# A change to a kernel

A Trainium2 kernel in raw Bass. Each change is traced through the code before it is run; then its result is given, and at the end why.

## The inputs

From the reference program:

~~~python
D_MODEL = 1024
BATCH = 1
SEQ = 256
DEPTH = 2
DA_HEADS = 4
DA_HEAD_DIM = 64
DA_V_DIM = 2 * DA_HEAD_DIM
ROPE_THETA = 500000.0
ROPE_ROT_DIM = DA_HEAD_DIM // 4
Q_BLOCK = 128
RET_HEADS = 4
RET_QK_DIM = 64
RET_V_DIM = 2 * RET_QK_DIM
RET_CHUNK = 128
RET_ROPE_THETA = 10000.0
DA_Q_W = DA_HEADS * 2 * DA_HEAD_DIM
DA_K_W = DA_HEADS * 2 * DA_HEAD_DIM
DA_V_W = DA_HEADS * DA_V_DIM
RET_Q_W = RET_HEADS * RET_QK_DIM
RET_K_W = RET_HEADS * RET_QK_DIM
RET_V_W = RET_HEADS * RET_V_DIM
RET_G_W = RET_V_W
GATE_W = 2 * D_MODEL
IN_W = DA_Q_W + DA_K_W + DA_V_W + RET_Q_W + RET_K_W + RET_V_W + RET_G_W + GATE_W
D_FF = 2816
N_EXPERTS = 8
TOP_K = 2
N_DENSE = (DEPTH + 1) // 2
N_MOE = DEPTH // 2
EPS = 1e-6
kernel_name = "hybrid_diffattn_retention_gated_moe"
_drawn_inputs = setup_inputs
def setup_inputs(seed: int = 0) -> dict:
    key = jax.random.key(seed)
    ks = jax.random.split(key, 24)
    f32 = jnp.float32
    def nrm(k, shape, fan_in):
        return jax.random.normal(k, shape, f32) * (fan_in ** -0.5)
    def gain(k, shape):
        return 1.0 + 0.05 * jax.random.normal(k, shape, f32)
    x = jax.random.normal(ks[0], (BATCH, SEQ, D_MODEL), f32)
    positions = jnp.broadcast_to(jnp.arange(SEQ, dtype=jnp.int32)[None, :], (BATCH, SEQ))
    return {
        "x": x,
        "positions": positions,
        "attn_norm": gain(ks[1], (DEPTH, D_MODEL)),
        "w_in": nrm(ks[2], (DEPTH, D_MODEL, IN_W), D_MODEL),
        "da_q_norm": gain(ks[3], (DEPTH, DA_HEAD_DIM)),
        "da_k_norm": gain(ks[4], (DEPTH, DA_HEAD_DIM)),
        "lam_q1": 0.1 * jax.random.normal(ks[5], (DEPTH, DA_HEAD_DIM), f32),
        "lam_k1": 0.1 * jax.random.normal(ks[6], (DEPTH, DA_HEAD_DIM), f32),
        "lam_q2": 0.1 * jax.random.normal(ks[7], (DEPTH, DA_HEAD_DIM), f32),
        "lam_k2": 0.1 * jax.random.normal(ks[8], (DEPTH, DA_HEAD_DIM), f32),
        "da_subln": gain(ks[9], (DEPTH, DA_V_DIM)),
        "w_proj_da": nrm(ks[10], (DEPTH, DA_V_W, D_MODEL), DA_V_W),
        "w_proj_ret": nrm(ks[11], (DEPTH, RET_V_W, D_MODEL), RET_V_W),
        "w_out": nrm(ks[12], (DEPTH, D_MODEL, D_MODEL), D_MODEL),
        "ffn_norm": gain(ks[13], (DEPTH, D_MODEL)),
        "dense_w1": nrm(ks[14], (N_DENSE, D_MODEL, D_FF), D_MODEL),
        "dense_w3": nrm(ks[15], (N_DENSE, D_MODEL, D_FF), D_MODEL),
        "dense_w2": nrm(ks[16], (N_DENSE, D_FF, D_MODEL), D_FF),
        "w_router": nrm(ks[17], (N_MOE, D_MODEL, N_EXPERTS), D_MODEL),
        "moe_w1": nrm(ks[18], (N_MOE, N_EXPERTS, D_MODEL, D_FF), D_MODEL),
        "moe_w3": nrm(ks[19], (N_MOE, N_EXPERTS, D_MODEL, D_FF), D_MODEL),
        "moe_w2": nrm(ks[20], (N_MOE, N_EXPERTS, D_FF, D_MODEL), D_FF),
    }
def setup_inputs(seed=0):
    import zlib
    import numpy as np
    out = dict(_drawn_inputs(seed))
    spreads = {}
    factors = {}
    for name, (base, spread) in spreads.items():
        noise = np.random.default_rng([zlib.crc32(name.encode()), seed]).standard_normal(out[name].shape)
        drawn = base * np.exp(spread * noise) if base else spread * noise
        out[name] = __import__('jax').numpy.asarray(drawn.astype(out[name].dtype))
    for name, factor in factors.items():
        out[name] = (out[name] * factor).astype(out[name].dtype)
    return out
~~~

## The kernel

This version passes the check below. Parts that the changes do not touch are left out, as marked.

~~~python
import math
from contextlib import ExitStack
import numpy as np
import concourse.bass as bass
from concourse import mybir
F32 = mybir.dt.float32
F32R = mybir.dt.float32r
I32 = mybir.dt.int32
U32 = mybir.dt.uint32
ALU = mybir.AluOpType
ACT = mybir.ActivationFunctionType
AX = mybir.AxisListType
P = 128
SEQ = 256
TT = SEQ // P
D = 1024
KC = D // P
# ... lines 18 to 23 left out
FF = 2816
FC = FF // P
E = 8
# ... lines 27 to 32 left out
UNIT = 2048
RAW, SPLIT = 6, 3
SLICES = FF // 256
IN_GROUPS = IN_W // 512
MIX_UNITS = 2 * IN_GROUPS + 4 + 4
FFN_UNITS = 2 * SLICES + FC // 2
WIDE = FF // 512
PIECES = WIDE + 1
MIX_BASE = [0, MIX_UNITS + FFN_UNITS]
DENSE_BASE = MIX_UNITS
MOE_BASE = MIX_BASE[1] + MIX_UNITS
OVER_BASE = MOE_BASE + E * FFN_UNITS
FEW = 64
SMALL = (2, 4, 6, 7)
BY_COUNT = {1: 0, 2: 6, 3: 1, 4: 5, 5: 2, 6: 4, 7: 3}
# ... lines 48 to 54 stand in the diff
def moe_orders():
    chain = [load for p in CHAIN for load in loads_of(p)]
    few = [load for p in SMALL for load in loads_of(p)]
    n_chain, n_few = (sum(count for _, _, count in loads) for loads in (chain, few))
    loaded, taken, done, n = [], [], 0, 0
# ... lines 60 to 72 left out
LOADS, TAKEN = moe_orders()
# ... lines 74 to 85 left out
Y_ZERO = E * P
# ... lines 87 to 89 left out
ZQK, ZV, ZR, ZRV, ZG = 0, 2048, 3072, 4096, 5120
SGA, SGB = 6144, 8192
# ... lines 92 to 95 left out
    at, out = 0, {}
# ... lines 97 to 126 left out
def build(nc, x, boot_d, positions, units_d, pairs_d, lasts_d, zeros_d, cols_d, rows_d, out):
    ctx = ExitStack()
    with ctx:
        def sb(name, shape, dt=F32):
            return ctx.enter_context(nc.sbuf_tensor(name, shape, dt))
        def sem(name):
            return ctx.enter_context(nc.semaphore(name))
# ... lines 134 to 146 left out
        sel = over("sel", 2 * TT * P)
        few_at = place[0]
        selT = over("selT", 2 * TT * P)
# ... lines 150 to 156 left out
        few_gT = over("few_gT", FC * FEW)[:, :].rearrange("p (c n) -> p c n", c=FC)
# ... lines 158 to 174 left out
        raw = sb("raw", [P, RAW, UNIT])
        wh_at = (nc.sbuf_base + 31) // 32 * 32
        wh = sb("wh", [P, SPLIT, UNIT], F32R)
        y_back_rows = nc.alloc_sbuf_tensor_at("y_back_rows", [P, D], F32, offset=wh_at)
        wl = sb("wl", [P, SPLIT, UNIT], F32R)
# ... lines 180 to 182 left out
        ys = nc.alloc_sbuf_tensor_at("ys", [P, TT, D], F32, offset=xt_at + 4 * 2 * KC * P)
# ... lines 184 to 191 left out
        y_d = nc.dram_tensor("y_rows", (Y_ZERO + 1, D), F32, kind="Internal").ap()
# ... lines 193 to 196 left out
        ident, mask, iota, before, fold, freq, g_sub, g_qk_t = (
            col(n) for n in ("ident", "mask", "iota", "before", "fold", "freq", "g_sub", "g_qk_t"))
# ... lines 199 to 237 left out
        comb = sb("comb", [P, TT, E])
# ... lines 239 to 252 left out
        ps = ctx.enter_context(nc.psum_tensor("ps", [P, 8, 512], F32))
# ... lines 254 to 263 left out
        lo_ready = sem("lo_ready")
        unit_used = sem("unit_used")
# ... lines 266 to 314 left out
        g_lo = sem("g_lo")
# ... lines 316 to 329 left out
        table_ready = sem("table_ready")
        sel_ready = sem("sel_ready")
        sel_tile = sem("sel_tile")
        gat = sem("gat")
        gat_hi = sem("gat_hi")
# ... lines 335 to 341 stand in the diff
        order_ready = sem("order_ready")
        y_back = [sem(f"y_back{r}") for r in range(4)]
        few_sig = sem("few_sig")
        few_half = sem("few_half")
        few_ready = sem("few_ready")
        few_tr = sem("few_tr")
        few_hi = sem("few_hi")
        few_lo = sem("few_lo")
        few_y = sem("few_y")
        few_sent = sem("few_sent")
# ... lines 352 to 356 left out
        few_sel_cp = sem("few_sel_cp")
        few_sum = [sem(f"few_sum{n}") for n in range(2)]
# ... lines 359 to 363 left out
        h_add = sem("h_add")
# ... lines 365 to 367 left out
        def l_no(p):
            return CHAIN.index(p) if isinstance(p, int) else p - len(SMALL)
# ... lines 370 to 373 left out
        def gate_places(p, s):
            bank = 6 * ((s + turn(p)) % 2)
            if s < WIDE:
                return ps[:, bank, :], ps[:, bank + 1, :], 512, slice(4 * s, 4 * s + 4)
            return ps[:, bank, 0:256], ps[:, bank, 256:512], 256, slice(4 * s, 4 * s + 2)
        def few_places(p, s):
            if s < WIDE:
                return ps[:, 2, 0:256], ps[:, 3, 0:256], 256
            return ps[:, 2, 0:P], ps[:, 2, P:2 * P], P
        def down_banks(p):
# ... lines 384 to 392 stand in the diff
            return few_no(p) * PIECES + s + 1
        def bank_free(p, s):
            return pieces_done(p, s) - 2 if s >= 2 else pieces_done(p, 0) - 1
        def boot(at, width):
            return boot_d[P * at:P * (at + width)].rearrange("(p n) -> p n", p=P)
        class Units:
# ... lines 399 to 405 left out
            def count(self, j):
                n = self.number(j)
                return self.at(used(n) if n < OVER_BASE else n + 1, self.per)
# ... lines 409 to 411 left out
            def splits(self, j):
                return self.at(self.split_no(j) + 1, self.per)
# ... lines 414 to 418 left out
            def split_slot(self, j):
                return self.split_no(j) % SPLIT
            def in_ring(self, j):
                return self.raw_slots == RAW and self.number(j) >= MOE_BASE
            def raw(self, j):
                n = self.number(j)
                if self.in_ring(j):
                    i, half = LOAD_OF[n]
                    return ring[i % RING][:, half * UNIT:(half + 1) * UNIT]
                return raw[:, n % self.raw_slots, :]
# ... lines 429 to 440 left out
        def load_unit(eng, U, j, of):
            m = U.number(j) - U.raw_slots
            if U.i is not None:
                eng.wait_ge(lo_ready, U.splits(j) - U.raw_slots)
            elif m >= 0:
                eng.wait_ge(lo_ready, SPLIT_NO[m] + 1)
            eng.dma_start(U.raw(j), of).then_inc(landed[U.number(j) % U.raw_slots], 16)
        def last_in(slots):
            return max(n for n in range(MOE_BASE) if n % RAW in slots)
        def load_ring(eng, i, e):
            p, j, count = LOADS[i]
            if i >= RING:
                q, first, n = LOADS[i - RING]
                m = NUMBER[q, first + n - 1]
                eng.wait_ge(*((unit_used, used(m)) if is_whole(m) else (lo_ready, SPLIT_NO[m] + 1)))
# ... lines 456 to 459 left out
            else:
                slots = {0: (0, 1), 2: (2, 3), 3: (4, 5)}[i]
                eng.wait_ge(lo_ready, SPLIT_NO[last_in(slots)] + 1)
            to = ring[i % RING]
            if count == 2:
                eng.dma_start(to, pairs_d[e * (FFN_UNITS // 2) + j // 2]).then_inc(loaded[i % RING], 16)
            else:
                eng.dma_start(to[:, 0:UNIT], lasts_d[e]).then_inc(loaded[i % RING], 16)
# ... lines 468 to 474 left out
        def split_hi(act, U, j):
            act.wait_ge(*U.landed(j))
            v = U.slot_free(j)
            if v is not None:
                act.wait_ge(unit_used, v)
            nc.scalar.activation(wh[:, U.split_slot(j), :], U.raw(j), ACT.Copy).then_inc(hi_ready, 1)
# ... lines 481 to 486 left out
        def split_lo(dve, U, j):
            dve.wait_ge(hi_ready, U.splits(j))
            v = U.slot_free(j)
            if v is not None:
                dve.wait_ge(unit_used, v)
            s = U.split_slot(j)
            nc.vector.tensor_tensor(wl[:, s, :], U.raw(j), wh[:, s, :].bitcast(F32),
                                    ALU.subtract).then_inc(lo_ready, 1)
        def product(o, xh, xl, bh, bl, start, stop):
            nc.tensor.matmul(o, xh, bh, start=start, stop=False)
            nc.tensor.matmul(o, xh, bl, start=False, stop=False)
            return nc.tensor.matmul(o, xl, bh, start=False, stop=stop)
# ... lines 499 to 519 left out
        def gemm_unit(pe, U, j, outs, xT, chunks, start, stop, between=None, first_tile=None):
# ... lines 521 to 524 left out
            if first_tile is not None:
                for o, t in outs:
# ... lines 527 to 530 left out
                    last.then_inc((first_tile, unit_used)[t], 1)
# ... lines 532 to 539 left out
            last.then_inc(unit_used, 1)
        tok = [slice(t * P, (t + 1) * P) for t in range(TT)]
        gT3 = [g[:, :].rearrange("p (c t n) -> p c t n", c=FC, t=TT) for g in (gT_h, gT_l)]
        moe_gT3 = [g[:, :].rearrange("p (c t n) -> p c t n", c=FC, t=1) for g in (moe_gT_h, moe_gT_l)]
# ... lines 544 to 550 left out
        def _(sp):
# ... lines 552 to 555 left out
            for n, (u, at, width) in enumerate(FIRST_PARTS):
                sp.dma_start(raw[:, u, at:at + width], boot(XT_PARTS[-1] + u * UNIT + at, width)).then_inc(first_part[n], 16)
# ... lines 558 to 586 left out
            with sp.If(n_over > 0):
                sp.wait_ge(unit_used, OVER_BASE)
                with sp.Fori(0, n_over) as k:
                    e = sp.value_load(otab[0:1, bass.ds(k + 8, 1)], min_val=0, max_val=E - 1)
                    U = Units(OVER_BASE, k, FFN_UNITS, SPLIT)
                    for u in range(FFN_UNITS):
                        if u < FFN_UNITS - 1:
                            of = pairs_d[e * (FFN_UNITS // 2) + u // 2][:, (u % 2) * UNIT:(u % 2 + 1) * UNIT]
                        else:
                            of = lasts_d[e]
                        load_unit(sp, U, u, of)
            out_v = out[0].rearrange("(t p) d -> p t d", p=P)
            sp.wait_ge(h_add, n_over * 4 + 6)
            sp.dma_start(out_v[:, :, 0:512], h[:, :, 0:512]).then_inc(stored, 16)
            sp.wait_ge(h_add, n_over * 4 + 7)
            sp.dma_start(out_v[:, 0, 512:D], h[:, 0, 512:D]).then_inc(stored, 16)
            sp.wait_ge(stored, 48)
        @block.gpsimd
        def _(pool):
# ... lines 606 to 610 left out
            def root(to, of):
                n_roots[0] += 1
                pool.wait_ge(ms_ready, n_roots[0])
                nc.gpsimd.tensor_tensor(to, of, nhalf[:, 0:of.shape[-1]], ALU.pow).then_inc(rs_ready, 1)
            for l in range(DEPTH):
# ... lines 616 to 637 left out
                if l == 0:
                    for e in range(1, E):
                        pool.dma_start(y_d[e * P:(e + 1) * P, :], zeros_d).then_inc(y_zero, 16)
            pool.wait_ge(unit_used, MIX_BASE[1] + MIX_UNITS)
            pool.dma_start(y_d[Y_ZERO:Y_ZERO + 1, :], zeros_d[0:1, :]).then_inc(y_sent, 16)
            def rows_in(d, n_rows, e):
                return d[0:n_rows, :].rearrange("(e r) d -> e r d", r=P)[e]
            def store_rows(p, e):
                pool.wait_ge(y_cp, 2 * l_no(p) + 2)
                pool.wait_ge(y_sent, 16 + 16 * l_no(p))
                pool.dma_start(rows_in(y_d, Y_ZERO, e), ys[:, 0, :]).then_inc(y_sent, 16)
            def few_store_rows(p, e):
# ... lines 650 to 658 stand in the diff
                           for p in range(1, E)]
            for p, j in IN_USE:
                if j == FFN_UNITS - 1 and p in CHAIN:
                    store_rows(p, order[p])
                elif j == FFN_UNITS - 1 and p != SMALL[-1]:
                    few_store_rows(p, order[p])
            pool.wait_ge(y_sent, 16 + 16 * len(CHAIN))
            pool.wait_ge(few_sent, 32 * (len(SMALL) - 1))
# ... lines 667 to 673 left out
        def _(act):
# ... lines 675 to 706 left out
            def mixers(l):
                U = Units(MIX_BASE[l])
                gain = g_attn[:, l, :]
                if l == 0:
                    first = mx(ZQK, KC)
# ... lines 712 to 735 left out
                def evac(g):
                    act.wait_ge(unit_used, U.count(2 * g + 1))
                    if g == 0:
                        act.wait_ge(rs_ready, ROOTS * l + 1)
                    for t in range(TT):
                        acc = ps[:, 2 * (g % 2) + t, :]
                        if g < 2:
                            to = mx(ZQK + t * 1024 + g * 512, 512)
                        elif g < 6:
                            to = mx((ZR, ZRV, ZG, ZV)[g - 2] + t * 512, 512)
                        else:
                            to = mx((SGA, SGB)[(g - 6) // 2] + t * 1024 + (g % 2) * 512, 512)
# ... lines 748 to 759 left out
                def exps(k):
                    act.wait_ge(nb_ready, 3 * l + k + 1)
                    for c in range(2):
                        for hd in ((0, 1), (2, 3), (0, 1, 2, 3))[k]:
                            t, n = (1, SEQ) if k < 2 else (0, P)
                            bank = (6, 6, 4)[k] + c
# ... lines 766 to 772 left out
                def pd_copy(r):
                    act.wait_ge(pd_tr, 3 * l + r + 1)
                    nc.scalar.activation(pdT[:, r], ps[:, (4, 5, 5)[r], :], ACT.Copy).then_inc(pd_cp, 1)
# ... lines 776 to 784 left out
                def yt(r):
                    act.wait_ge(yt_tr, 4 * l + r + 1)
                    c = 2 * (r % 2)
                    to = YR_h[:, c:c + 2].rearrange("p c t n -> p c (t n)") if r < 2 else two_chunks(0, c)
# ... lines 789 to 846 left out
            def h_copy(r):
                act.wait_ge(xt_tr, 8 + r + 1)
                nc.scalar.activation(XT_f[:, 2 * r:2 * r + 2, :], ps[:, 4 + r, :].rearrange("p (a n) -> p a n", a=2),
                                     ACT.Copy).then_inc(xf_act, 1)
            def half_squares(half, tiles=range(TT)):
                to = mx(ZQK, 2048).rearrange("p (t n) -> p t n", t=TT)
# ... lines 853 to 857 left out
            def dense():
                def sigm(j):
                    act.wait_ge(unit_used, Units(DENSE_BASE).count(2 * j + 1))
# ... lines 861 to 898 left out
            for t in range(TT):
                act.wait_ge(logit, t + 1)
                nc.scalar.activation(lgT[:, tok[t]], ps[:, 2 * t, 0:P], ACT.Copy).then_inc(lgt_cp, 1)
            half_squares(1, (1,))
            def gathered_hi(base):
                for n in range(2):
                    act.wait_ge(gat, base + n + 1)
                    nc.scalar.activation(XT_h[:, 4 * n:4 * n + 4, 0], ps[:, 6 + n, :].rearrange("p (c n) -> p c n", c=4),
                                         ACT.Copy).then_inc(gat_hi, 1)
# ... lines 908 to 910 left out
            def few_rows_whole(p):
                for n in range(2):
                    act.wait_ge(few_rows_tr, few_no(p) + n + 1)
                    nc.scalar.activation(few_X[:, 4 * n:4 * n + 4], ps[:, FEW_ROWS[n], :].rearrange("p (c a n) -> p c a n", c=4, a=2),
                                         ACT.Copy).then_inc(few_rows, 1)
            def rows_hi(p, n):
                act.wait_ge(xr_tr, 2 * (l_no(p) - 1) + n + 1)
                nc.scalar.activation(XT_h[:, 4 * n:4 * n + 4, 0],
                                     ps[:, rows_bank(p) + n, :].rearrange("p (c n) -> p c n", c=4),
                                     ACT.Copy).then_inc(xr_hi, 1)
            def sigm(p, U, j0, s):
                z, _, width, _ = gate_places(p, s)
                act.wait_ge(unit_used, U.count(j0 + 4 * s + 1))
                act.wait_ge(g_half, pieces_done(p, s) - 1)
                nc.scalar.activation(moe_sgm[:, 0:width], z, ACT.Sigmoid).then_inc(sig_done, 1)
            def hi(p, s):
                _, _, width, chunks = gate_places(p, s)
                act.wait_ge(g_tr, pieces_done(p, s))
# ... lines 929 to 931 left out
            def few_sigm(p, U, s):
                z, _, width = few_places(p, s)
                act.wait_ge(unit_used, U.count(4 * s + 1))
                if few_done(p, s) > 1:
                    act.wait_ge(few_half, few_done(p, s) - 1)
                nc.scalar.activation(few_sgm[:, 0:width], z, ACT.Sigmoid).then_inc(few_sig, 1)
            def few_copy(p, s):
                act.wait_ge(few_tr, few_done(p, s))
# ... lines 940 to 945 left out
            def few_unit(p, U, j):
# ... lines 947 to 952 left out
                if u == 0:
                    few_sigm(p, U, WIDE)
                    few_copy(p, WIDE - 1)
                if u == 1:
                    few_copy(p, WIDE)
                if u == 8 and few_no(p) % 2 == 1 and few_no(p) + 1 < len(SMALL):
# ... lines 959 to 972 stand in the diff
                if u < 0 and k == 2:
                    sigm(p, U, 0, s)
                if u < 0 and k == 3 and s >= 1:
                    hi(p, s - 1)
                if u == 0:
                    sigm(p, U, 0, WIDE)
                    hi(p, WIDE - 1)
# ... lines 980 to 985 left out
                if u == 6 and scatter is not None:
                    act.wait_ge(st_tr, scatter)
                    nc.scalar.activation(selT[:, 0:SEQ], ps[:, 6, 0:SEQ], ACT.Copy).then_inc(st_cp, 1)
                then = ahead_of(U, j)
                if then is not None and not (scatter is None and (p, j) == (0, 0)):
                    split_hi(act, *then)
                if u == SLICES - 1:
# ... lines 993 to 999 stand in the diff
            def late_expert(p, U, first, scatter):
                gathered_hi(first)
                for j in range(AHEAD):
                    split_hi(act, U, j)
                for j in range(FFN_UNITS):
                    large_unit(p, U, j, scatter)
# ... lines 1006 to 1019 left out
            act.wait_ge(h_add, n_over * 4 + 8)
            act.dma_start(out[0, P:SEQ, 512:D], h[:, 1, 512:D]).then_inc(stored, 16)
        @block.tensor
        def _(pe):
            def transpose(o, i):
                return nc.tensor.transpose(o, i, ident)
# ... lines 1026 to 1039 left out
            def mixers(l):
# ... lines 1041 to 1058 left out
                def ret_scores(hd):
                    part = slice((hd % 2) * HD, (hd % 2 + 1) * HD)
                    q, k = retT[part, hd // 2], retT[part, 2 + hd // 2]
                    bank = 4 + hd % 2
# ... lines 1063 to 1104 left out
                for n in range(2 * IN_GROUPS):
# ... lines 1106 to 1110 left out
                    outs = [(ps[:, 2 * (g % 2) + t, :], t) for t in range(TT)]
# ... lines 1112 to 1183 left out
                for u in range(4):
# ... lines 1185 to 1187 left out
                    outs = [(ps[:, 2 * n + t, :], t) for t in range(TT)]
# ... lines 1189 to 1191 left out
            def dense():
                U = Units(DENSE_BASE)
                def g_transposes(j):
                    pe.wait_ge(g_ready, j + 1)
                    if j >= 2:
                        pe.wait_ge(g_lo, j - 1)
# ... lines 1198 to 1203 left out
                for j in range(SLICES):
                    if j >= 2:
                        pe.wait_ge(g_ready, j - 1)
                    outs = [(ps[:, 2 * (j % 2) + t, :], t) for t in range(TT)]
# ... lines 1208 to 1217 left out
                for u in range(SLICES - 2):
                    pe.wait_ge(g_lo, u + 1)
# ... lines 1220 to 1222 left out
                pe.wait_ge(g_lo, SLICES)
                pe.wait_ge(lo_ready, U.splits(FFN_UNITS - 1))
                for n in range(2):
                    for u in (SLICES - 2, SLICES - 1):
                        s = U.split_slot(2 * SLICES + u)
                        for a in range(2):
                            b = slice(a * D + n * 512, a * D + (n + 1) * 512)
                            for banks, t in down_outs:
                                last = product(ps[:, banks[n], :], gT3[0][:, 2 * u + a, t], gT3[1][:, 2 * u + a, t],
                                               wh[:, s, b], wl[:, s, b], False, u == SLICES - 1 and a == 1)
                            if n == 1 and u == SLICES - 2 and a == 0:
                                norm_T(2, 0)
                        if n == 1:
# ... lines 1236 to 1254 stand in the diff
                for _ in range(WARM):
                    nc.tensor.matmul(ps[:, 7, 0:P], ones[:, :], ones[:, :], start=True, stop=True)
            warm_up()
            mixers(0)
            dense()
# ... lines 1260 to 1269 left out
            def keep_busy_wide():
                pe.wait_ge(lo_ready, SPLIT_NO[MOE_BASE] + 1)
# ... lines 1272 to 1295 left out
            for t in range(TT):
                pe.wait_ge(lgt_cp, t + 1)
                nc.tensor.matmul(ps[:, 2 * t + 1, 0:E], lgT[:, tok[t]], fold, start=True, stop=True).then_inc(logit, 1)
# ... lines 1299 to 1323 left out
            def gather_rows(p):
                pe.wait_ge(chain_sel, l_no(p))
# ... lines 1326 to 1349 left out
            def g_transposes(p, s):
                width = gate_places(p, s)[2]
                pe.wait_ge(g_ready, pieces_done(p, s))
                pe.wait_ge(g_lo, pieces_done(p, s) - 1)
                for a in range(width // P):
                    last = transpose(ps[:, TURNED, a * P:(a + 1) * P], moe_gbuf[:, a * P:(a + 1) * P])
                last.then_inc(g_tr, 1)
            def scatter(p, b, q, r):
                n, t = divmod(r, 2)
                if r == 0:
                    pe.wait_ge(st_cp, q)
                if t == 0:
                    pe.wait_ge(y_cp, 2 * l_no(p) + n + 1)
# ... lines 1363 to 1384 stand in the diff
                z1, z3, _, _ = gate_places(p, s)
                if k == 0:
                    pe.wait_ge(g_ready, bank_free(p, s))
                if s < WIDE:
                    gemm_unit(pe, U, j0 + j, [((z1, z3)[k // 2], b)], (XT_h, XT_l),
                              range(4 * (k % 2), 4 * (k % 2) + 4), k % 2 == 0, k % 2 == 1)
                else:
                    gemm_unit(pe, U, j0 + j, [(ps[:, 6 * ((s + turn(p)) % 2), :], b)], (XT_h, XT_l),
                              range(4 * k, 4 * k + 4), k == 0, k == 1)
            def large_unit(p, U, j, x_ready, scatter_at=None):
                u = j - 2 * SLICES
                if u < 0:
# ... lines 1397 to 1399 left out
                    if j == 4 and not (isinstance(p, int) and p == 0):
                        pe.wait_ge(y_cp, 2 * l_no(p))
# ... lines 1402 to 1405 left out
                if u == 2 and scatter_at is None and p != CHAIN[-1]:
                    gather_rows(CHAIN[l_no(p) + 1])
                if u == 5 and scatter_at is not None:
                    sel_transposes(p, 0, None)
                if scatter_at is not None and u >= SLICES - 2:
# ... lines 1411 to 1418 stand in the diff
                pe.wait_ge(few_ready, few_done(p, s))
                if few_done(p, s) > 1:
                    pe.wait_ge(few_lo, few_done(p, s) - 1)
                for a in range(few_places(p, s)[2] // P):
                    last = transpose(ps[:, FEW_TURNED, a * P:(a + 1) * P], few_gbuf[:, a * P:(a + 1) * P])
                last.then_inc(few_tr, 1)
            def few_halves(o, x, of, start, stop):
                for half in range(2):
                    at = slice(half * FEW, (half + 1) * FEW)
                    last = nc.tensor.matmul(o[at], x, of[half], start=start, stop=stop, tile_position=(0, half * FEW))
                return last
            def few_gate_unit(p, U, j):
# ... lines 1431 to 1434 left out
                if j == 2 and few_no(p) > 0:
                    pe.wait_ge(few_y, 2 * few_no(p))
                if s > 0 and k == 0:
                    pe.wait_ge(few_half, few_done(p, s - 1))
                if s > 0 and k == 2:
                    pe.wait_ge(few_ready, few_done(p, s - 1))
                pe.wait_ge(*U.landed(j))
                w = U.raw(j).rearrange("p (c n) -> p c n", c=4)
                for a in range(4):
                    c = 4 * (k % 2) + a
                    if s < WIDE:
                        o, of = (z1, z3)[k // 2], [w[:, a, half * width:(half + 1) * width] for half in range(2)]
                    else:
                        o = ps[:, 2, 0:2 * P].rearrange("p (z n) -> p z n", z=2)
                        by_matrix = w[:, a, :].rearrange("p (z h n) -> p z h n", z=2, h=2)
                        of = [by_matrix[:, :, half] for half in range(2)]
                    last = few_halves(o, few_X[:, c, few_no(p) % 2, :], of, c == 0, c == KC - 1)
# ... lines 1452 to 1463 stand in the diff
                u = j - 2 * SLICES
                if u < 0:
                    few_gate_unit(p, U, j)
                    if k == 1 and s >= 1:
                        few_transposes(p, s - 1)
                    return
                few_down_unit(p, U, u)
                if u == 0:
                    few_transposes(p, WIDE)
                if u == 6 and few_no(p) % 2 == 1 and few_no(p) + 1 < len(SMALL):
                    few_gather_rows(SMALL[few_no(p) + 1])
# ... lines 1475 to 1493 stand in the diff
                    few_gather_rows(SMALL[0])
                if p in SMALL:
                    few_unit(p, units_of(p), j)
                else:
                    large_unit(p, units_of(p), j, (xr_lo, 2 * l_no(p) - 1) if p else (gat_lo, 1))
# ... lines 1499 to 1501 left out
            with pe.If(n_over > 0):
                with pe.Fori(0, n_over) as k:
                    pe.wait_ge(h_add, k * 4 + 8)
# ... lines 1505 to 1509 left out
        def _(dve):
# ... lines 1511 to 1515 left out
            tt, ts, stt = nc.vector.tensor_tensor, nc.vector.tensor_scalar, nc.vector.scalar_tensor_tensor
# ... lines 1517 to 1576 left out
            def norm_factors(n):
                dve.wait_ge(sq_done, 2 * n + 2)
                ts(ssq[:, 0:TT], ssq[:, 0:TT], 1.0 / D, EPS, ALU.mult, ALU.add).then_inc(ms_ready, 1)
# ... lines 1580 to 1602 left out
            def mixers(l):
                U = Units(MIX_BASE[l])
                gain = g_attn[:, l, :]
                if l == 0:
                    first = mx(ZQK, KC)
# ... lines 1608 to 1629 left out
                def decay_scores(hd):
                    dve.wait_ge(ret_s, 4 * l + hd + 1)
                    bank = 4 + hd % 2
# ... lines 1633 to 1869 left out
            for t in range(TT):
                dve.wait_ge(logit, 3 + t)
                of = ps[:, 2 * t + 1, 0:E]
# ... lines 1873 to 1914 left out
            def expert_order():
# ... lines 1916 to 1919 left out
                key = load[:, 1, 1:E]
# ... lines 1921 to 1951 left out
            def few_select_last():
                dve.wait_ge(xr_tr, 2 * (len(CHAIN) - 1))
# ... lines 1954 to 1995 left out
            def gate(p, s):
                z, _, width, _ = gate_places(p, s)
                dve.wait_ge(sig_done, pieces_done(p, s))
                dve.wait_ge(g_tr, pieces_done(p, s) - 1)
                tt(moe_gbuf[:, 0:width], z, moe_sgm[:, 0:width], ALU.mult).then_inc(g_half, 1)
            def up(p, U, j0, s):
                _, v, width, _ = gate_places(p, s)
                dve.wait_ge(unit_used, U.count(j0 + min(4 * s + 3, 2 * SLICES - 1)))
                dve.wait_ge(g_half, pieces_done(p, s))
                tt(moe_gbuf[:, 0:width], v, moe_gbuf[:, 0:width], ALU.mult).then_inc(g_ready, 1)
            def lo(p, s):
                _, _, width, chunks = gate_places(p, s)
                dve.wait_ge(g_hi, pieces_done(p, s))
                tt(moe_gT3[1][:, chunks, 0], ps[:, TURNED, 0:width].rearrange("p (a n) -> p a n", n=P),
                   moe_gT3[0][:, chunks, 0].bitcast(F32), ALU.subtract).then_inc(g_lo, 1)
            def rows_lo(p, n):
                dve.wait_ge(xr_hi, 2 * (l_no(p) - 1) + n + 1)
                tt(XT_l[:, 4 * n:4 * n + 4, 0], ps[:, rows_bank(p) + n, :].rearrange("p (c n) -> p c n", c=4),
                   XT_h[:, 4 * n:4 * n + 4, 0].bitcast(F32), ALU.subtract).then_inc(xr_lo, 1)
            def add_rows(r):
                t, a = divmod(r, 2)
                dve.wait_ge(y_back[r], 16)
                if a == 1:
                    dve.wait_ge(h_add, r)
                stt(h[:, t, :], back[r][:, 0:D], tw[:, 1 + a, t:t + 1], h[:, t, :], ALU.mult, ALU.add)\
                    .then_inc(h_add, 1)
            def add_back(q, e, r):
                n, t = divmod(r, 2)
                dve.wait_ge(sc_done, q * 4 + (r - 3))
                dve.wait_ge(h_add, q * 4 + 4)
                v = h[:, t, n * 512:(n + 1) * 512]
                stt(v, ps[:, 4 + r, :], comb[:, t, bass.ds(e, 1)], v, ALU.mult, ALU.add).then_inc(h_add, 1)
            def few_gate(p, s):
                z, _, width = few_places(p, s)
                dve.wait_ge(few_sig, few_done(p, s))
                if few_done(p, s) > 1:
                    dve.wait_ge(few_tr, few_done(p, s) - 1)
                tt(few_gbuf[:, 0:width], z, few_sgm[:, 0:width], ALU.mult).then_inc(few_half, 1)
            def few_up(p, U, s):
                _, v, width = few_places(p, s)
                dve.wait_ge(unit_used, U.count(min(4 * s + 3, 2 * SLICES - 1)))
                dve.wait_ge(few_half, few_done(p, s))
                tt(few_gbuf[:, 0:width], v, few_gbuf[:, 0:width], ALU.mult).then_inc(few_ready, 1)
            def few_copy(p, s):
                dve.wait_ge(few_hi, few_done(p, s))
# ... lines 2041 to 2045 left out
                ins.then_inc(few_lo, 1)
            def few_unit(p, U, j):
# ... lines 2048 to 2059 left out
                if u == 1:
                    few_copy(p, WIDE)
                if u == 3 and few_no(p) % 2 == 1 and few_no(p) + 1 < len(SMALL):
                    few_select(SMALL[few_no(p) + 1:few_no(p) + 3])
                if u == 2 and p == SMALL[-1]:
                    few_select_last()
            def few_add(r):
# ... lines 2067 to 2074 stand in the diff
                first = isinstance(p, int) and p == 0
                if u < 0 and k == 0 and s >= 1:
                    up(p, U, 0, s - 1)
                if u < 0 and k == 2:
                    gate(p, s)
# ... lines 2080 to 2113 left out
            few_last = None
            for p, j in IN_USE:
                if p in SMALL:
                    if (p, j) == (SMALL[-1], 0):
                        dve.wait_ge(order_ready, 1)
                        few_last = dve.value_load(otab[0:1, 1 + BY_COUNT[p]:2 + BY_COUNT[p]], min_val=1, max_val=MIDDLE)
# ... lines 2120 to 2134 left out
def unit_order(inp):
# ... lines 2136 to 2138 left out
    def unit(chunks):
        order.append(np.stack(chunks, 1).reshape(P, 4 * 512))
# ... lines 2141 to 2153 left out
    def ffn(w1, w3, w2, wide):
        w1, w3, w2 = rows_by_chunk(w1), rows_by_chunk(w3), rows_by_chunk(w2)
        for s in range(wide):
            for w in (w1, w3):
                for half in range(2):
                    unit([w[half * 4 + c][:, s * 512:(s + 1) * 512] for c in range(4)])
        for j in range(2 * wide, SLICES):
# ... lines 2161 to 2168 stand in the diff
    for e in range(E):
        ffn(inp["moe_w1"][0][e], inp["moe_w3"][0][e], inp["moe_w2"][0][e], WIDE)
    assert len(order) == OVER_BASE
    return np.stack(order)
def packed(inp):
# ... lines 2174 to 2215 left out
~~~

## The check

Each version is built for the chip and then run in the instruction-level simulator with its race detector on. The run must end, and the outputs must be finite and agree with the reference within bounds. A version can fail by a data race, a semaphore race, a deadlock, NaN or inf, wrong values, a read of memory that it has not written, or a refusal by the build. The simulator fills memory that was never written with NaN and refuses most reads of bytes that still belong to an earlier tile.

## Change 1, to the kernel above

~~~diff
--- before.py
+++ after.py
@@ -48,7 +48,7 @@
 MIDDLE = E - 1
 LARGE = MIDDLE - len(SMALL)
 CHAIN = tuple(p for p in range(E) if p not in SMALL)
-FEW_FROM, FEW_ALONE = 6, 12
+FEW_FROM, FEW_ALONE = 6, 16
 RING = 5
 def loads_of(p):
     return [(p, j, min(2, FFN_UNITS - j)) for j in range(0, FFN_UNITS, 2)]
@@ -335,7 +335,6 @@
         gat_lo = sem("gat_lo")
         st_tr = sem("st_tr")
         st_cp = sem("st_cp")
-        y_first = sem("y_first")
         y_cp = sem("y_cp")
         y_sent = sem("y_sent")
         yidx_ready = sem("yidx_ready")
@@ -384,9 +383,11 @@
             return (6, 7) if turn(p) else (0, 1)
         def rows_bank(p):
             return down_banks(p)[0]
-        TURNED, FEW_TURNED, FEW_DOWN = 4, 5, 3
+        TURNED, FEW_TURNED = 4, 5
         FEW_ROWS = (2, 5)
         FEW_SUMS = (0, 1, 6, 7)
+        def few_down_banks(p):
+            return (3, TURNED) if p == SMALL[-1] else (3, 3)
         def pieces_done(p, s):
             return SLICES + l_no(p) * PIECES + s + 1
         def few_done(p, s):
@@ -650,9 +651,10 @@
                 pool.wait_ge(few_y, 2 * few_no(p) + 2)
                 if few_no(p) > 0:
                     pool.wait_ge(few_sent, 32 * few_no(p))
-                for n in range(2):
-                    pool.dma_start(rows_in(y_d, Y_ZERO, e)[0:FEW, n * 512:(n + 1) * 512],
-                                   ys[n * FEW:(n + 1) * FEW, 1, 0:512]).then_inc(few_sent, 16)
+                for half in range(2):
+                    to = rows_in(y_d, Y_ZERO, e)[0:FEW, :].rearrange("r (n h d) -> r h n d", n=2, h=2)[:, half]
+                    of = ys[half * FEW:(half + 1) * FEW, 1, 0:512].rearrange("p (n d) -> p n d", n=2)
+                    pool.dma_start(to, of).then_inc(few_sent, 16)
             pool.wait_ge(y_zero, 16 * MIDDLE)
             pool.wait_ge(order_ready, 1)
             order = [0] + [pool.value_load(otab[0:1, 1 + BY_COUNT[p]:2 + BY_COUNT[p]], min_val=1, max_val=MIDDLE)
@@ -959,14 +961,14 @@
                     few_rows_whole(SMALL[few_no(p) + 1])
                 if u == 6 and p == SMALL[-1]:
                     act.wait_ge(few_sel_tr, 1)
-                    nc.scalar.activation(selT[:, 0:SEQ], ps[:, TURNED, 0:SEQ], ACT.Copy).then_inc(few_sel_cp, 1)
+                    nc.scalar.activation(selT[:, 0:SEQ], ps[:, FEW_ROWS[0], 0:SEQ], ACT.Copy).then_inc(few_sel_cp, 1)
                 if u == SLICES - 1:
                     if few_no(p) > 0:
                         act.wait_ge(few_sent, 32 * few_no(p))
-                    act.wait_ge(unit_used, U.count(j))
                     for n in range(2):
+                        act.wait_ge(unit_used, U.count(j - 1 + n if p == SMALL[-1] else j))
                         at = slice(256 * n, 256 * n + 256)
-                        nc.scalar.activation(ys[:, 1, at], ps[:, FEW_DOWN, at], ACT.Copy).then_inc(few_y, 1)
+                        nc.scalar.activation(ys[:, 1, at], ps[:, few_down_banks(p)[n], at], ACT.Copy).then_inc(few_y, 1)
             def large_unit(p, U, j, scatter=None):
                 s, k = divmod(j, 4)
                 u = j - 2 * SLICES
@@ -993,7 +995,7 @@
                     if isinstance(p, int) and p > 0:
                         act.wait_ge(y_sent, 16 + 16 * l_no(p))
                     banks = down_banks(p)
-                    act.wait_ge(y_first, l_no(p) + 1)
+                    act.wait_ge(unit_used, U.count(j - 1))
                     nc.scalar.activation(ys[:, 0, 0:512], ps[:, banks[0], :], ACT.Copy).then_inc(y_cp, 1)
                     act.wait_ge(unit_used, U.count(j))
                     nc.scalar.activation(ys[:, 0, 512:D], ps[:, banks[1], :], ACT.Copy).then_inc(y_cp, 1)
@@ -1236,19 +1238,22 @@
                             last.then_inc(unit_used, 1)
                     if n == 0:
                         last.then_inc(down_half, 1)
-            def down_unit(pe, U, j, outs, gT, u, halves=None):
+            def down_unit(pe, U, j, outs, gT, u):
                 pe.wait_ge(lo_ready, U.splits(j))
                 s = U.split_slot(j)
-                steps = [(a, n) for a in range(2) for n in range(2)]
-                if halves is not None:
-                    steps.sort(key=lambda step: step[1])
-                for a, n in steps:
-                    b = slice(a * D + n * 512, a * D + (n + 1) * 512)
-                    for banks, t in outs:
-                        last = product(ps[:, banks[n], :], gT[0][:, 2 * u + a, t], gT[1][:, 2 * u + a, t],
-                                       wh[:, s, b], wl[:, s, b], u == 0 and a == 0, u == SLICES - 1 and a == 1)
-                    if halves is not None and (a, n) == (1, 0):
-                        last.then_inc(halves, 1)
+                for a in range(2):
+                    for n in range(2):
+                        b = slice(a * D + n * 512, a * D + (n + 1) * 512)
+                        for banks, t in outs:
+                            last = product(ps[:, banks[n], :], gT[0][:, 2 * u + a, t], gT[1][:, 2 * u + a, t],
+                                           wh[:, s, b], wl[:, s, b], u == 0 and a == 0, u == SLICES - 1 and a == 1)
+                last.then_inc(unit_used, 1)
+            def down_half_unit(pe, U, j, banks, gT, n):
+                pe.wait_ge(lo_ready, U.splits(j))
+                s = U.split_slot(j)
+                for a in range(4):
+                    c, b = FC - 4 + a, slice(a * 512, (a + 1) * 512)
+                    last = product(ps[:, banks[n], :], gT[0][:, c, 0], gT[1][:, c, 0], wh[:, s, b], wl[:, s, b], False, a == 3)
                 last.then_inc(unit_used, 1)
             def warm_up():
                 pe.wait_ge(pool_const, 2)
@@ -1363,22 +1368,10 @@
                 nc.tensor.matmul(ps[:, 4 + r, :], selT[:, b * SEQ + t * P:b * SEQ + (t + 1) * P],
                                  ys[:, b, n * 512:(n + 1) * 512], start=True, stop=True).then_inc(sc_done, 1)
             def last_units(p, b, U, j0, q):
+                pe.wait_ge(g_lo, pieces_done(p, WIDE))
                 for n in range(2):
-                    for u in (SLICES - 2, SLICES - 1):
-                        if n == 0:
-                            pe.wait_ge(g_lo, pieces_done(p, u // 2))
-                        pe.wait_ge(lo_ready, U.splits(j0 + u))
-                        s = U.split_slot(j0 + u)
-                        for a in range(2):
-                            at = slice(a * D + n * 512, a * D + (n + 1) * 512)
-                            last = product(ps[:, down_banks(p)[n], :], moe_gT3[0][:, 2 * u + a, 0], moe_gT3[1][:, 2 * u + a, 0],
-                                           wh[:, s, at], wl[:, s, at], False, u == SLICES - 1 and a == 1)
-                        if n == 1:
-                            last.then_inc(unit_used, 1)
-                            scatter(p, b, q, u - (SLICES - 2))
-                    if n == 0:
-                        last.then_inc(y_first, 1)
-                for r in range(2, 4):
+                    down_half_unit(pe, U, j0 + SLICES - 2 + n, down_banks(p), moe_gT3, n)
+                for r in range(4):
                     scatter(p, b, q, r)
             def gate_unit(p, b, U, j, j0=0):
                 s, k = divmod(j, 4)
@@ -1411,8 +1404,12 @@
                     if u == SLICES - 2:
                         last_units(p, 0, U, 2 * SLICES, scatter_at)
                     return
+                if u >= SLICES - 2:
+                    pe.wait_ge(g_lo, pieces_done(p, WIDE))
+                    down_half_unit(pe, U, j, down_banks(p), moe_gT3, u - (SLICES - 2))
+                    return
                 pe.wait_ge(g_lo, pieces_done(p, u // 2))
-                down_unit(pe, U, j, [(down_banks(p), 0)], moe_gT3, u, y_first if u == SLICES - 1 else None)
+                down_unit(pe, U, j, [(down_banks(p), 0)], moe_gT3, u)
                 if u == 0:
                     g_transposes(p, WIDE)
             def few_transposes(p, s):
@@ -1452,12 +1449,28 @@
                 last.then_inc(unit_used, 1)
             def few_down_unit(p, U, u):
                 j = 2 * SLICES + u
-                pe.wait_ge(few_lo, few_done(p, u // 2))
+                n = u - (SLICES - 2)
+                pe.wait_ge(few_lo, few_done(p, u // 2 if n < 0 else WIDE))
                 pe.wait_ge(*U.landed(j))
-                w = U.raw(j).rearrange("p (a n d) -> p a n d", a=2, n=2)
-                for a in range(2):
-                    last = few_halves(ps[:, FEW_DOWN, :], few_gT[:, 2 * u + a, :], [w[:, a, n] for n in range(2)],
-                                      u == 0 and a == 0, u == SLICES - 1 and a == 1)
+                banks = few_down_banks(p)
+                if u == 0 and p == SMALL[-1]:
+                    pe.wait_ge(y_cp, 2 * len(CHAIN))
+                if n < 0:
+                    w = U.raw(j).rearrange("p (a n h d) -> p a h n d", a=2, n=2, h=2)
+                    for a in range(2):
+                        x, first = few_gT[:, 2 * u + a, :], u == 0 and a == 0
+                        if banks[0] == banks[1]:
+                            o = ps[:, banks[0], :].rearrange("p (n d) -> p n d", n=2)
+                            last = few_halves(o, x, [w[:, a, half] for half in range(2)], first, False)
+                        else:
+                            for m in range(2):
+                                o = ps[:, banks[m], m * 256:(m + 1) * 256]
+                                last = few_halves(o, x, [w[:, a, half, m] for half in range(2)], first, False)
+                else:
+                    w = U.raw(j).rearrange("p (a h d) -> p a h d", a=4, h=2)
+                    for a in range(4):
+                        last = few_halves(ps[:, banks[n], n * 256:(n + 1) * 256], few_gT[:, FC - 4 + a, :],
+                                          [w[:, a, half] for half in range(2)], False, a == 3 and (n == 1 or banks[0] != banks[1]))
                 last.then_inc(unit_used, 1)
             def few_unit(p, U, j):
                 s, k = divmod(j, 4)
@@ -1475,19 +1488,21 @@
                 if u == 5 and p == SMALL[-1]:
                     pe.wait_ge(few_sel, len(SMALL) // 2 + 1)
                     for t in range(TT):
-                        last = transpose(ps[:, TURNED, tok[t]], sel[:, t * SEQ:t * SEQ + P])
+                        last = transpose(ps[:, FEW_ROWS[0], tok[t]], sel[:, t * SEQ:t * SEQ + P])
                     last.then_inc(few_sel_tr, 1)
                 if u == SLICES - 1 and p == SMALL[-1]:
                     few_scatter()
             def few_scatter():
                 pe.wait_ge(few_sel_cp, 1)
                 pe.wait_ge(y_cp, 2 * len(CHAIN))
-                pe.wait_ge(few_y, 2 * len(SMALL))
-                for t in range(TT):
-                    for n in range(2):
-                        at = slice(n * FEW, (n + 1) * FEW)
-                        nc.tensor.matmul(ps[:, FEW_SUMS[2 * n + t], :], selT[at, tok[t]], ys[at, 1, 0:512],
-                                         start=True, stop=True).then_inc(few_sum[n], 1)
+                for n in range(2):
+                    pe.wait_ge(few_y, 2 * len(SMALL) - 1 + n)
+                    for t in range(TT):
+                        for half in range(2):
+                            at = slice(half * FEW, (half + 1) * FEW)
+                            last = nc.tensor.matmul(ps[:, FEW_SUMS[2 * t + half], n * 256:(n + 1) * 256], selT[at, tok[t]],
+                                                    ys[at, 1, n * 256:(n + 1) * 256], start=True, stop=True)
+                        last.then_inc(few_sum[n], 1)
             gather(1)
             for p, j in IN_USE:
                 if (p, j) == (0, FEW_FROM - 2):
@@ -2067,8 +2082,9 @@
                 n, t = divmod(r, 2)
                 dve.wait_ge(few_sum[n], t + 1)
                 dve.wait_ge(h_add, 4)
-                v = h[:, t, n * 512:(n + 1) * 512]
-                stt(v, ps[:, FEW_SUMS[r], :], comb[:, t, bass.ds(few_last, 1)], v, ALU.mult, ALU.add).then_inc(h_add, 1)
+                v = h[:, t, n * 512:(n + 1) * 512].rearrange("p (h d) -> p h d", h=2)
+                bank = FEW_SUMS[2 * t]
+                stt(v, ps[:, bank:bank + 2, n * 256:(n + 1) * 256], comb[:, t, bass.ds(few_last, 1)], v, ALU.mult, ALU.add).then_inc(h_add, 1)
             def large_unit(p, U, j, scatter_at=None):
                 s, k = divmod(j, 4)
                 u = j - 2 * SLICES
@@ -2161,8 +2177,11 @@
             at = slice(j * 256, (j + 1) * 256)
             for half in range(2):
                 unit([np.concatenate([w1[half * 4 + c][:, at], w3[half * 4 + c][:, at]], 1) for c in range(4)])
-        for c in range(0, FC, 2):
+        for c in range(0, FC - 4 if wide else FC, 2):
             unit([w2[c][:, 0:512], w2[c][:, 512:D], w2[c + 1][:, 0:512], w2[c + 1][:, 512:D]])
+        if wide:
+            for n in range(2):
+                unit([w2[c][:, n * 512:(n + 1) * 512] for c in range(FC - 4, FC)])
     mixer(0)
     ffn(inp["dense_w1"][0], inp["dense_w3"][0], inp["dense_w2"][0], 0)
     mixer(1)
~~~

### Trace

**Step 1, the hunks.**
- `FEW_ALONE` goes from 12 to 16, which alters the interleave of `IN_USE`.
- `y_first` is removed.
- `FEW_DOWN` is replaced by `few_down_banks(p)`: (3, 4) for the last small expert, (3, 3) otherwise.
- The Pool store of small rows takes a column layout (n, h, d) split by half.
- ACT: the sel copy reads bank 2 instead of 4, and the `few_y` copies wait separately for the last small expert. The chain copy waits on `unit_used` at unit j-1 instead of `y_first`.
- PE: `down_unit` loses `halves`, and `down_half_unit` is new. `last_units`, `large_unit` and `few_down_unit` use it or its layout.
- PE: the sel transposes move to bank 2, and `few_scatter` gets a new bank layout over `FEW_SUMS`.
- DVE: `few_add` reads two banks, 256 columns of each.
- Packing: the last four chunks of `w2` become two units, one per column half, for the MoE experts.

**Step 2, shapes and packing.** SLICES is 11, FC is 22 and FFN_UNITS is 22+11 = 33. For an MoE expert `range(0, FC - 4, 2)` gives 9 units (chunks 0 to 17), and two more hold chunks 18 to 21, so 11 in all. `OVER_BASE` therefore stands. The dense layer passes `wide` = 0 and keeps its old layout, which its own code still reads in `slice(a * D + n * 512, ...)`. In `down_half_unit`, a = 0 reads chunk 18 at columns 0:512 of the unit and a = 3 reads chunk 21 at 1536:2048. This agrees with `unit([w2[c][:, n * 512:(n + 1) * 512] for c in range(FC - 4, FC)])`.

**Step 3, the chain's last units.** u = 9 writes `banks[0]` and u = 10 writes `banks[1]`, both with start False on banks opened at u = 0. Does the early wait cover chunks 20 and 21? `pe.wait_ge(g_lo, pieces_done(p, WIDE))` covers the last piece, and its transposes were issued at u == 0, so there is no cycle. `y_first` had one waiter, ACT's `act.wait_ge(y_first, l_no(p) + 1)`. It is now `U.count(j - 1)`, which is unit u = 9, the one that completes `banks[0]`. ACT reads `banks[0]` while PE writes `banks[1]`: separate banks. In `last_units`, r = 0 waits on `y_cp`, which ACT raises after unit 31 alone, and that unit is incremented before any scatter. This closes.

**Step 4, small experts' down product.** For p = 2, `w[:, a, half]` from `"p (a n h d) -> p a h n d"` is [P, 2, 256], and the output is bank 3 viewed as [P, 2, 256]. Partition half*64+r, column n*256+d therefore holds output column n*512+half*256+d. The tail units write `n * 256:(n + 1) * 256` with `w[:, a, half]`, which is the same column. The Pool store's `"r (n h d) -> r h n d"` with `[:, half]` lands it there. The first start covers all 512 columns of bank 3, in both 64-partition halves, so the tail accumulates. Values agree.

**Step 5, bank 4 for p = 7.** Can chain readers of `TURNED` still be active? At u == 0, `pe.wait_ge(y_cp, 2 * len(CHAIN))` waits for 8, after chain expert 5 has passed its `g_lo` waits and copies. The order of `IN_USE` is left out; 16 units alone would put p = 7's down units (j = 22 on) after the chain. Bank 3 opens at u = 0 after `few_transposes(p, 4)` at j = 21 waited on `few_ready`, so DVE's last read of bank 3 is behind it. For p = 7 both banks receive a start, since `first` is true at a == 0 for m = 0 and m = 1.

**Step 6, ACT's split copy.** For n = 0 ACT waits for unit 31 and reads bank 3, while PE works on unit 32 in bank 4. For n = 1 it waits for unit 32. No shared bank. For the other small experts both waits are for unit 32, because both halves lie in bank 3.

**Step 7, sel transposes in bank 2.** Last user of bank 2 is piece WIDE's gate, read by `few_sigm`, `few_gate` and `few_up`. At u == 0 `few_transposes(p, WIDE)` waits on `few_ready` for that piece, and the sel transposes come at u == 5. The gather of further rows into bank 2 requires `few_no(p) + 1 < len(SMALL)`, false for p = 7.

**Step 8, `few_scatter` run by hand.** `FEW_SUMS` = (0, 1, 6, 7).
- n = 0, after `few_y` ≥ 7: t = 0 writes columns 0:256 of bank 0 (half 0) and bank 1 (half 1), then `few_sum[0]` = 1. t = 1 writes columns 0:256 of banks 6 and 7, then `few_sum[0]` = 2.
- n = 1, after `few_y` ≥ 8: t = 0 writes columns 256:512 of banks 0 and 1, then `few_sum[1]` = 1. t = 1 does likewise in 6 and 7.

Do row tiles share a bank? Half 0 uses partitions 0 to 63 and banks 0 and 6; half 1 uses 64 to 127 and banks 1 and 7. They do not.

**Step 9, the readers of those banks.** `few_add(0)` has n = 0, t = 0: it waits `few_sum[0]` ≥ 1 and `h_add` ≥ 4, then reads `ps[:, 0:2, 0:256]`. `few_add(1)` reads `ps[:, 6:8, 0:256]`. Before the change, result r had bank `FEW_SUMS[r]` to itself, so a later write never touched a bank being read. Now PE's n = 1, t = 0 matmul writes bank 0, columns 256:512, on all partitions. What holds it behind `few_add(0)`? PE's only wait between n = 0 and n = 1 is `pe.wait_ge(few_y, 2 * len(SMALL) - 1 + n)`, and `few_y` is raised by ACT, which at that point waits on `few_sent` and `unit_used`. Neither comes from DVE's `few_add`, and no `h_add` wait appears in `few_scatter`.

Unit 32 is issued before the scatter, so ACT's second copy can finish while PE does n = 0, and PE can go straight on. DVE starts `few_add(0)` once `few_sum[0]` is 1. A VectorE read and a TensorE write then stand on the same bank and same quadrants with nothing between them.

The Trainium skill's PSUM page states that such a pair collides even at disjoint columns, that the hardware does not arbitrate, and that guarding must go by bank and quadrant. Banks 6 and 7 repeat the pattern with `few_add(1)`.

**Step 10, the rest.** The new `few_add` operands are [P, 2, 256] on both sides, with one PSUM input, and read legally across two banks. The column mapping h*256+d within n*512 matches Step 4. The `h_add` counts 5 to 8 keep their meaning, so the output stores still match.

**Step 11, weighing.** Layouts, accumulation starts and the removed semaphore all close. What remains is Step 9: DVE's read of banks 0 and 1 (then 6 and 7) for the first half is unordered with PE's write of the second half into them. The bytes differ, so a check by bytes alone would let it through, and values would then agree. A check by bank reports it whatever the schedule, as nothing orders the pair. The forecast is a PSUM bank conflict in `few_scatter` against `few_add`.

Verdict before the run: it fails with a data race (chance of passing: 20 in 100).

### Result

The version failed with a data race.

~~~text
PsumBankConflict: PSUM bank conflict (core 0): DVE READ(ps) and the earlier PE WRITE(ps) both use PSUM bank 0, partitions 0-31, and nothing orders them: the earlier instruction is PE instruction #5268 and engine DVE is only synchronized with PE instructions through #5265.
Prior Instruction I-9521 :  PE Matmult wait:S[few_y]>=8 out=[dt.float32@ps_set+256:[[4096, 128], [1, 256]]] in=[dt.float32@ys_76_set+1280:[[2048, 64], [1, 256]], dt.float32@selT_54_set:[[512, 64], [1, 128]]] start_tensor_calc=True stop_tensor_calc=True tile_size=(64, 128) tile_position=(0, 0) 
Current Instruction I-11888 : DVE TensorScalarPtr out=[dt.float32@h_set:[[2048, 128], [1, 512]]] in=[dt.float32@ps_set:[[4096, 128], [512, 2], [1, 256]], dt.float32@comb_set:R[DVE_tmp_11891][[16, 128], [1, 1]], dt.float32@h_set:[[2048, 128], [1, 512]]] op0=AluOpType.mult reverse0=False op1=AluOpType.add reverse1=False apply_transpose=False is_tensor_scalar_addr=False is_scalar_tensor_tensor=True is_tensor_tensor_scan=False negate_second_output=False  update:S[h_add]++1
~~~

## Trying a fix

Step 9 found this fault: PE #5268, the `n` = 1, `t` = 0 matmul waiting only on `few_y` >= 8, writes bank 0 while DVE I-11888, `few_add(0)`, reads it, synchronized only through #5265. A repair must order each second-half write after the `few_add` of that `t`; banks 6 and 7 need likewise.

~~~diff
--- before.py
+++ after.py
@@ -1499,4 +1499,6 @@
                     pe.wait_ge(few_y, 2 * len(SMALL) - 1 + n)
                     for t in range(TT):
+                        if n == 1:
+                            pe.wait_ge(h_add, 5 + t)
                         for half in range(2):
                             at = slice(half * FEW, (half + 1) * FEW)
~~~

`few_add(0)` and `few_add(1)` likely raise `h_add` to 5 and 6, so each pair of banks is read before PE writes it again. Both adds need only `few_sum[0]` and `h_add` >= 4, neither of which comes from the second-half matmuls, so no cycle is visible. The call order of `few_add` is left out, but SP's waits for 6 and 7 agree with it. A second fault behind the first remains the main risk. Chance of passing: 85 in 100.

The patched version passed the check.

The run confirms the wait on `h_add`, and with it the guessed call order of `few_add`; the patched version was not run on a chip. The patch cures the fault and keeps the change's layouts. The try's "must" is too strict: the pair would also be ordered if each first-half add waited for the second-half matmuls of its `t`, through `few_sum[1]`. It gives up an overlap: the second-half matmuls now stay behind the matching first-half add, and so behind the four `add_rows` that it waits for. The run tested no hunk alone.

## Why change 1 failed

The rule that decides is that PSUM is guarded by bank and quadrant, not by bytes. It is the Trainium skill's PSUM page's, and the message applies it. Before the change the output bank was `FEW_SUMS[2 * n + t]`, so each of the four results had a bank to itself and no later write met a reader there.

An overlap on the chip would do harm: the page gives wrong read data and `PSUM_COLLISION`, disjoint columns included.

The trace in hindsight. Step 9 decided it: "Now PE's n = 1, t = 0 matmul writes bank 0, columns 256:512", with PE's only intervening wait on `few_y`. Recounted: chunks 0 to 17 make 9 units plus 2, `y_cp` reaches 8 with `CHAIN` = (0, 1, 3, 5), and `few_y` stands at 7 then 8. Step 5's "16 units alone would put p = 7's down units" after the chain is a guess over left-out lines, though the `y_cp` wait carries that step. Step 9's second conflict, banks 6 and 7 against `few_add(1)`, is not in the message, which names only the first; in the patched version n = 1, t = 1 waits for `h_add` ≥ 6 before it writes them. The pass supports steps 2 and 4, whose layouts the patched version keeps.

To carry over. When a change lets PSUM results produced in turn share a bank, check each later write against every other engine's access to an earlier result by bank and quadrant, not by bytes, and look for waits, direct or through other engines, that put one before the other.
